# Projection-and-scoring phase: index heads, top-k rounds and projection units placed by estimated engine time, the DMA and Pool streams walking the same plan, and the round count handed on to attention

A Trainium2 kernel in raw Bass, reviewed for correctness before it was run.

## The reference

~~~python
import jax, jax.numpy as jnp
from jax import lax
import numpy as np
D_MODEL = 1024
BATCH = 1
SEQ = 1024
DEPTH = 2
DEC_BATCH = 8
DEC_SEQ = 16
PAST_LEN = 512
CHUNK = 64
N_MIXERS = 2
N_A = (DEPTH + 1) // 2
N_B = DEPTH // 2
A_HEADS = 16
A_KV_HEADS = 4
A_HEAD_DIM = D_MODEL // A_HEADS
A_GROUP = A_HEADS // A_KV_HEADS
IDX_HEADS = 8
IDX_DIM = 64
TOPK_MAX = 256
Q_BLOCK = 128
A_SPLITS = [A_HEADS * A_HEAD_DIM, A_KV_HEADS * A_HEAD_DIM, A_KV_HEADS * A_HEAD_DIM,
            IDX_HEADS * IDX_DIM, IDX_DIM, IDX_HEADS]
A_IN = sum(A_SPLITS)
GLA_HEADS = 4
GLA_DK = D_MODEL // 2 // GLA_HEADS
GLA_DV = D_MODEL // GLA_HEADS
GLA_RANK = 16
GLA_TAU = 16.0
GLA_CHUNK = 64
B_SPLITS = [GLA_HEADS * GLA_DK, GLA_HEADS * GLA_DK, GLA_HEADS * GLA_DV, D_MODEL, GLA_RANK]
B_IN = sum(B_SPLITS)
D_FF = 4 * D_MODEL
EPS = 1e-6
kernel_name = 'dsa_gla_streaming_encoder_step'
def rmsnorm(x, g):
    xf = x.astype(jnp.float32)
    y = xf * lax.rsqrt(jnp.mean(xf * xf, axis=-1, keepdims=True) + EPS)
    return (y * g.astype(jnp.float32)).astype(x.dtype)
def split_cols(h, sizes):
    offs = np.cumsum(sizes)[:-1].tolist()
    return jnp.split(h, offs, axis=-1)
def sq_relu_mlp(x, w_up, w_down):
    return jnp.square(jax.nn.relu(x @ w_up)) @ w_down
def dsa_project(x, w_in):
    B, T, _ = x.shape
    q, k, v, qi, ki, wt = split_cols(x @ w_in, A_SPLITS)
    return (q.reshape(B, T, A_KV_HEADS, A_GROUP, A_HEAD_DIM),
            k.reshape(B, T, A_KV_HEADS, A_HEAD_DIM),
            v.reshape(B, T, A_KV_HEADS, A_HEAD_DIM),
            qi.reshape(B, T, IDX_HEADS, IDX_DIM), ki, wt)
def dsa_attend(q, qi, wt, q_pos, k, v, ki, topk):
    L = k.shape[1]
    s = jnp.einsum('bqhd,bld->bqhl', qi, ki).astype(jnp.float32) * (IDX_DIM ** -0.5)
    w = wt.astype(jnp.float32) * (IDX_HEADS ** -0.5)
    score = jnp.einsum('bqhl,bqh->bql', jax.nn.relu(s), w)
    limit = (q_pos // CHUNK + 1) * CHUNK
    adm = jnp.arange(L)[None, :] < limit[:, None]
    score = jnp.where(adm[None], score, -jnp.inf)
    _, idx = lax.top_k(score, topk)
    valid = idx < limit[None, :, None]
    k_sel = jax.vmap(lambda kk, ii: kk[ii])(k, idx)
    v_sel = jax.vmap(lambda vv, ii: vv[ii])(v, idx)
    logits = jnp.einsum('bqhgd,bqjhd->bqhgj', q, k_sel).astype(jnp.float32) * (A_HEAD_DIM ** -0.5)
    logits = jnp.where(valid[:, :, None, None, :], logits, -jnp.inf)
    p = jax.nn.softmax(logits, axis=-1).astype(v.dtype)
    o = jnp.einsum('bqhgj,bqjhd->bqhgd', p, v_sel)
    return o.reshape(o.shape[0], o.shape[1], A_HEADS * A_HEAD_DIM)
def dsa_prompt(x, w_in, w_o):
    B, S, _ = x.shape
    q, k, v, qi, ki, wt = dsa_project(x, w_in)
    topk = min(TOPK_MAX, S // 4)
    nb = S // Q_BLOCK
    def blocks(a):
        return jnp.moveaxis(a.reshape((B, nb, Q_BLOCK) + a.shape[2:]), 1, 0)
    pos = jnp.arange(S, dtype=jnp.int32).reshape(nb, Q_BLOCK)
    o = lax.map(lambda a: dsa_attend(a[0], a[1], a[2], a[3], k, v, ki, topk),
                (blocks(q), blocks(qi), blocks(wt), pos))
    o = jnp.moveaxis(o, 0, 1).reshape(B, S, A_HEADS * A_HEAD_DIM)
    return o @ w_o, k, v, ki
def dsa_sample(x, c_k, c_v, c_ki, w_in, w_o):
    B, T, _ = x.shape
    q, k, v, qi, ki, wt = dsa_project(x, w_in)
    past = c_k.shape[1]
    k_all = jnp.concatenate([c_k.astype(k.dtype), k], axis=1)
    v_all = jnp.concatenate([c_v.astype(v.dtype), v], axis=1)
    ki_all = jnp.concatenate([c_ki.astype(ki.dtype), ki], axis=1)
    topk = min(TOPK_MAX, (past + T) // 4)
    pos = past + jnp.arange(T, dtype=jnp.int32)
    o = dsa_attend(q, qi, wt, pos, k_all, v_all, ki_all, topk)
    return o @ w_o, k, v, ki
def gla_project(x, w_in, w_a2, b_a):
    B, T, _ = x.shape
    q, k, v, g, a = split_cols(x @ w_in, B_SPLITS)
    la = jax.nn.log_sigmoid((a @ w_a2 + b_a).astype(jnp.float32)) / GLA_TAU
    shp = (B, T, GLA_HEADS, GLA_DK)
    return (q.reshape(shp).astype(jnp.float32) * (GLA_DK ** -0.5),
            k.reshape(shp).astype(jnp.float32),
            v.reshape(B, T, GLA_HEADS, GLA_DV).astype(jnp.float32),
            la.reshape(shp), g)
def gla_chunk(S0, q, k, v, la):
    C = q.shape[1]
    b = jnp.cumsum(la, axis=1)
    causal = jnp.tril(jnp.ones((C, C), dtype=bool))
    diff = b[:, :, None] - b[:, None, :]
    decay = jnp.exp(jnp.where(causal[None, :, :, None, None], diff, -jnp.inf))
    A = jnp.einsum('bthk,bshk,btshk->bhts', q, k, decay)
    o = (jnp.einsum('bthk,bhkv->bthv', q * jnp.exp(b), S0)
         + jnp.einsum('bhts,bshv->bthv', A, v))
    bC = b[:, -1]
    S1 = (jnp.exp(bC)[..., None] * S0
          + jnp.einsum('bshk,bshv->bhkv', k * jnp.exp(bC[:, None] - b), v))
    return S1, o
def gla_output(o, g, norm_g, w_o):
    B, T = o.shape[0], o.shape[1]
    o = rmsnorm(o, norm_g).reshape(B, T, GLA_HEADS * GLA_DV)
    o = o * jax.nn.silu(g.astype(jnp.float32))
    return o.astype(g.dtype) @ w_o
def gla_prompt(x, w_in, w_a2, b_a, norm_g, w_o):
    B, S, _ = x.shape
    q, k, v, la, g = gla_project(x, w_in, w_a2, b_a)
    n = S // GLA_CHUNK
    def chunks(a):
        return jnp.moveaxis(a.reshape((B, n, GLA_CHUNK) + a.shape[2:]), 1, 0)
    S0 = jnp.zeros((B, GLA_HEADS, GLA_DK, GLA_DV), jnp.float32)
    S_fin, o = lax.scan(lambda s, xs: gla_chunk(s, xs[0], xs[1], xs[2], xs[3]), S0,
                        (chunks(q), chunks(k), chunks(v), chunks(la)))
    o = jnp.moveaxis(o, 0, 1).reshape(B, S, GLA_HEADS, GLA_DV)
    return gla_output(o, g, norm_g, w_o), S_fin.astype(x.dtype)
def gla_sample(x, state, w_in, w_a2, b_a, norm_g, w_o):
    q, k, v, la, g = gla_project(x, w_in, w_a2, b_a)
    S1, o = gla_chunk(state.astype(jnp.float32), q, k, v, la)
    return gla_output(o, g, norm_g, w_o), S1.astype(x.dtype)
def setup_inputs(seed: int = 0) -> dict:
    key = jax.random.key(seed)
    ks = jax.random.split(key, 20)
    f32 = jnp.float32
    nrm = lambda k, shp, s: jax.random.normal(k, shp, f32) * s
    return {
        'x_prompt': nrm(ks[0], (BATCH, SEQ, D_MODEL), 1.0),
        'x_sample': nrm(ks[1], (DEC_BATCH, DEC_SEQ, D_MODEL), 1.0),
        'cache_k': nrm(ks[2], (N_A, DEC_BATCH, PAST_LEN, A_KV_HEADS, A_HEAD_DIM), 1.0),
        'cache_v': nrm(ks[3], (N_A, DEC_BATCH, PAST_LEN, A_KV_HEADS, A_HEAD_DIM), 1.0),
        'cache_kidx': nrm(ks[4], (N_A, DEC_BATCH, PAST_LEN, IDX_DIM), 1.0),
        'state_gla': nrm(ks[5], (N_B, DEC_BATCH, GLA_HEADS, GLA_DK, GLA_DV), 1.0),
        'norm_mix': 1.0 + nrm(ks[6], (DEPTH, D_MODEL), 0.01),
        'norm_ffn': 1.0 + nrm(ks[7], (DEPTH, D_MODEL), 0.01),
        'norm_final': 1.0 + nrm(ks[8], (D_MODEL,), 0.01),
        'a_w_in': nrm(ks[9], (N_A, D_MODEL, A_IN), D_MODEL ** -0.5),
        'a_w_o': nrm(ks[10], (N_A, A_HEADS * A_HEAD_DIM, D_MODEL), (A_HEADS * A_HEAD_DIM) ** -0.5),
        'b_w_in': nrm(ks[11], (N_B, D_MODEL, B_IN), D_MODEL ** -0.5),
        'b_w_a2': nrm(ks[12], (N_B, GLA_RANK, GLA_HEADS * GLA_DK), GLA_RANK ** -0.5),
        'b_b_a': nrm(ks[13], (N_B, GLA_HEADS * GLA_DK), 0.1),
        'b_norm': 1.0 + nrm(ks[14], (N_B, GLA_DV), 0.01),
        'b_w_o': nrm(ks[15], (N_B, GLA_HEADS * GLA_DV, D_MODEL), (GLA_HEADS * GLA_DV) ** -0.5),
        'ffn_w_up': nrm(ks[16], (DEPTH, D_MODEL, D_FF), D_MODEL ** -0.5),
        'ffn_w_down': nrm(ks[17], (DEPTH, D_FF, D_MODEL), D_FF ** -0.5),
    }
def reference(x_prompt, x_sample, cache_k, cache_v, cache_kidx, state_gla,
              norm_mix, norm_ffn, norm_final, a_w_in, a_w_o,
              b_w_in, b_w_a2, b_b_a, b_norm, b_w_o, ffn_w_up, ffn_w_down):
    hp, hs = x_prompt, x_sample
    kp_l, vp_l, ip_l, sp_l = [], [], [], []
    ks_l, vs_l, is_l, ss_l = [], [], [], []
    for i in range(DEPTH):
        j = i // N_MIXERS
        up = rmsnorm(hp, norm_mix[i])
        us = rmsnorm(hs, norm_mix[i])
        if i % N_MIXERS == 0:
            mp, k1, v1, i1 = dsa_prompt(up, a_w_in[j], a_w_o[j])
            ms, k2, v2, i2 = dsa_sample(us, cache_k[j], cache_v[j], cache_kidx[j], a_w_in[j], a_w_o[j])
            kp_l.append(k1); vp_l.append(v1); ip_l.append(i1)
            ks_l.append(k2); vs_l.append(v2); is_l.append(i2)
        else:
            mp, s1 = gla_prompt(up, b_w_in[j], b_w_a2[j], b_b_a[j], b_norm[j], b_w_o[j])
            ms, s2 = gla_sample(us, state_gla[j], b_w_in[j], b_w_a2[j], b_b_a[j], b_norm[j], b_w_o[j])
            sp_l.append(s1); ss_l.append(s2)
        hp = hp + mp
        hs = hs + ms
        hp = hp + sq_relu_mlp(rmsnorm(hp, norm_ffn[i]), ffn_w_up[i], ffn_w_down[i])
        hs = hs + sq_relu_mlp(rmsnorm(hs, norm_ffn[i]), ffn_w_up[i], ffn_w_down[i])
    y_prompt = rmsnorm(hp, norm_final)
    y_sample = rmsnorm(hs, norm_final)
    k_prompt = jnp.stack(kp_l)
    v_prompt = jnp.stack(vp_l)
    kidx_prompt = jnp.stack(ip_l)
    gla_prompt_state = jnp.stack(sp_l)
    k_sample = jnp.stack(ks_l)
    v_sample = jnp.stack(vs_l)
    kidx_sample = jnp.stack(is_l)
    gla_sample_state = jnp.stack(ss_l)
    return (y_prompt, y_sample, k_prompt, v_prompt, kidx_prompt, gla_prompt_state,
            k_sample, v_sample, kidx_sample, gla_sample_state)
_drawn_inputs = setup_inputs
def setup_inputs(seed=0):
    import zlib
    import numpy as np
    out = dict(_drawn_inputs(seed))
    spreads = {}
    factors = {}
    for name, (base, spread) in spreads.items():
        noise = np.random.default_rng([zlib.crc32(name.encode()), seed]).standard_normal(out[name].shape)
        drawn = base * np.exp(spread * noise) if base else spread * noise
        out[name] = __import__('jax').numpy.asarray(drawn.astype(out[name].dtype))
    for name, factor in factors.items():
        out[name] = (out[name] * factor).astype(out[name].dtype)
    return out
~~~

## The kernel before

This version passed the check below.

Parts that the change does not touch are left out, as marked.

~~~python
from contextlib import ExitStack
import numpy as np
import concourse.bass as bass
from concourse import mybir
F32 = mybir.dt.float32
F32R = mybir.dt.float32r
U32 = mybir.dt.uint32
ACT = mybir.ActivationFunctionType
ALU = mybir.AluOpType
AX = mybir.AxisListType
P = 128
D = 1024
KB = D // P
SEQ, DEC_B, DEC_T, PAST = 1024, 8, 16, 512
NT_P = SEQ // P
NT = NT_P + 1
TOK = NT * P
GRP = 3
NG = NT // GRP
GW = GRP * P
HEADS, KVH, HD = 16, 4, 64
IH, ID = 8, 64
TOPK_P, TOPK_S = 256, (PAST + DEC_T) // 4
CHUNK = 64
A_IN = HEADS * HD + 2 * KVH * HD + IH * ID + ID + IH
GH, DK, DV, RANK = 4, 128, 256, 16
TAU = 16.0
B_IN = 2 * GH * DK + GH * DV + D + RANK
FF = 4 * D
CW = 256
EPS = 1e-6
FILL = -3.0e38
MARK = -3.2e38
CUT = -3.1e38
NEG = -1.0e30
LEVELS = (64, 32, 16, 8, 4, 2, 1)
def bc(ap, n):
    return ap.rearrange("(a n) -> a n", a=1).broadcast_to([P, n])
class Block:
# ... lines 40 to 49 left out
    def sb(self, name, shape, dt=F32):
        return self.ctx.enter_context(self.nc.sbuf_tensor(f"{self.name}_{name}", shape, dt))
    def ps(self, name, shape, dt=F32):
        return self.ctx.enter_context(self.nc.psum_tensor(f"{self.name}_{name}", shape, dt))
    def sem(self, name):
        self.sems.append(self.nc.alloc_semaphore(f"{self.name}_{name}"))
        return self.sems[-1]
class Shared:
    def __init__(self, nc, ctx, name, ident):
        def sb(what, shape, dt=F32):
            return ctx.enter_context(nc.sbuf_tensor(f"{name}_{what}", shape, dt))
# ... lines 61 to 64 left out
class TokenStage:
    XS = 4
# ... lines 67 to 104 left out
    def act_sumsq(self, e, t):
        if self.normed:
# ... lines 107 to 109 left out
            e.activation(self.junk[:, :], self.tile(t), ACT.Square, accum_out=self.ss[:, t:t + 1])\
# ... lines 111 to 128 left out
    def dve_norm(self, e, t):
        if self.normed:
# ... lines 131 to 139 left out
            e.scalar_tensor_tensor(self.u[:, t % 2, :], self.tile(t), self.rstd[:, t:t + 1], self.g[:, :],
# ... lines 141 to 148 left out
    def pe_transpose(self, e, t):
# ... lines 150 to 153 left out
        src = self.u[:, t % 2, :] if self.normed else self.tile(t)
        for half in range(2):
# ... lines 156 to 160 left out
            mm.then_inc(self.t_done, 1)
    def sp_store(self, e, t):
        e.wait_ge(self.u_ready, t + 1)
        e.dma_start(self.y(t), self.u[:, t % 2, :]).then_inc(self.stored[t % 2], 16)
# ... lines 165 to 169 left out
TERMS = ((0, 0), (0, 1), (1, 0))
class Gemm:
    NB = 4
    def __init__(self, b, sh, chunks, preset, slot0=0, h=None, residual=None, next_w=None):
        self.b, self.sh, self.chunks, self.preset, self.h, self.residual = b, sh, chunks, preset, h, residual
        self.next_w, self.slot0 = next_w, slot0
        NB = self.NB
# ... lines 177 to 189 left out
        for ci, c in enumerate(chunks):
            M = c["w"].shape[1]
# ... lines 192 to 215 left out
    def loads_before(self, ci):
        return ci // 2 - (self.preset and ci % 2 == 0)
    def splits(self, ci):
        return ci + 1 - self.preset
    def sp_load_w(self, sp, ci):
        if ci > len(self.chunks) or (ci == len(self.chunks) and self.next_w is None):
            return
        src = self.next_w if ci == len(self.chunks) else self.chunks[ci]["w"]
        if ci >= 2 and self.splits(ci - 2) > 0:
            sp.wait_ge(self.wlo_done, self.splits(ci - 2))
        sp.dma_start(self.sh.raw[:, self.slot(ci), :, 0:self.width(ci)], src.rearrange("(k p) n -> p k n", p=P))\
            .then_inc(self.w_in[ci % 2], 16)
    def act_w_hi(self, act, ci):
        if ci > len(self.chunks) or (ci == len(self.chunks) and self.next_w is None):
            return
        M = self.width(ci)
        act.wait_ge(self.w_in[ci % 2], 16 * (self.loads_before(ci) + 1))
        if ci >= 2:
            act.wait_ge(self.unit_done, self.of[ci - 2][-1]["i"] + 1)
        act.activation(self.sh.whi[:, self.slot(ci), :, 0:M], self.sh.raw[:, self.slot(ci), :, 0:M], ACT.Copy).then_inc(self.whi_done, 1)
    def pool_w_lo(self, pool, ci):
        if ci > len(self.chunks) or (ci == len(self.chunks) and self.next_w is None):
            return
        M = self.width(ci)
        pool.wait_ge(self.whi_done, self.splits(ci))
        pool.tensor_tensor(self.sh.wlo[:, self.slot(ci), :, 0:M], self.sh.raw[:, self.slot(ci), :, 0:M],
                           self.sh.whi[:, self.slot(ci), :, 0:M].bitcast(F32), ALU.subtract).then_inc(self.wlo_done, 1)
    def sp_load_res(self, sp, u):
        if self.residual is not None:
# ... lines 245 to 247 left out
            sp.dma_start(self.res[:, u["i"] % self.NB, :], self.residual(u["t"])[:, c0:c0 + CW])\
                .then_inc(self.res_in[u["i"] % self.NB], 16)
    def sp_store(self, sp, u):
        if u["stores"]:
            sp.wait_ge(self.unit_out, u["i"] + 1)
# ... lines 253 to 267 left out
    def pe_unit(self, pe, u):
        i, NB = u["i"], self.NB
        if u is self.of[u["c"]][0] and self.splits(u["c"]) > 0:
            pe.wait_ge(self.wlo_done, self.splits(u["c"]))
        if i >= NB:
            pe.wait_ge(self.unit_out, i - NB + 1)
# ... lines 274 to 321 left out
def gemm_phase(nc, name, sh, chunks, preset=False, slot0=0, src_dram=None, gamma=None, residual=None, h=None, next_w=None,
               next_gamma=None, spill=()):
    with Block(nc, name) as b:
# ... lines 325 to 333 left out
        NCH = len(chunks)
# ... lines 335 to 337 left out
        with nc.Block() as block:
            @block.sync
            def _(sp):
# ... lines 341 to 361 left out
                if spill:
                    sp.wait_ge(spilled, 16 * len(spill))
            @block.scalar
            def _(act):
# ... lines 366 to 454 left out
def mlp_phase(nc, name, sh, h, w_up, w_down, next_gamma, next_w=None, y=None):
    NCH = FF // CW
    FB = CW // P
    UU = NG * FB
    DU = NT * (D // 512)
    with Block(nc, name) as b:
# ... lines 461 to 483 left out
        with nc.Block() as block:
# ... lines 485 to 493 left out
            def _(act):
                act.dma_start(up_raw, up_src(1)).then_inc(up_in, 16)
                def body(i, first, last):
                    act.wait_ge(dn_in, i * 16 + 16)
                    if not first:
# ... lines 499 to 534 left out
            def _(pool):
                def body(i, first, last):
                    pool.wait_ge(dn_hi_done, i + 1)
                    pool.tensor_tensor(dn_lo, dn_raw, dn_hi.bitcast(F32), ALU.subtract).then_inc(dn_lo_done, 1)
# ... lines 539 to 546 left out
            def _(pe):
                w_up_s, w_dn_s = (up_hi, up_lo), (dn_hi, dn_lo)
                x_s, hid_s = (sh.xhi, sh.xlo), (hid_hi, hid_lo)
                def body(i, first, last):
                    if not first:
                        pe.wait_ge(up_lo_done, i)
# ... lines 553 to 565 left out
                    for v in range(DU):
# ... lines 567 to 572 left out
                        for k in range(FB):
                            for a, c in TERMS:
                                mm = pe.matmul(dn_acc[:, v % 3, :], hid_s[c][:, k, t * P:(t + 1) * P],
                                               w_dn_s[a][:, k, half * 512:(half + 1) * 512],
                                               start=(n == 0), stop=(n == len(TERMS) * FB - 1))
                                n += 1
                        mm.then_inc(dn_done, 1)
# ... lines 580 to 586 left out
            def _(dve):
                def body(i, first, last):
                    for u in range(UU):
                        g, j = u // FB, u % FB
# ... lines 591 to 600 left out
                        cols = h[:, t, half * 512:(half + 1) * 512]
                        dve.wait_ge(dn_done, i * DU + (v + 1))
                        dve.tensor_tensor(cols, dn_acc[:, v % 3, :], cols, ALU.add).then_inc(added, 1)
                        if last and half == 1:
                            if t >= 1:
                                tail.dve_norm(dve, t - 1)
                            if t >= 2 and y is None:
                                tail.dve_lo(dve, t - 2)
                chunks_loop(dve, body)
                tail.dve_norm(dve, NT - 1)
                if y is None:
                    tail.dve_lo(dve, NT - 2)
                    tail.dve_lo(dve, NT - 1)
T0 = TOPK_P // P
ROUNDS = TOPK_P // 8
BEGUN = {NT_P - 3: 12}
SCORE_AT = {t: sum((i + 1) * P for i in range(T0, t)) for t in range(T0, NT_P + 1)}
def pieces(x, L):
    n = 1 if L <= 512 else 2
    return x[:, 0:n, 0:L // n] if len(x.shape) == 3 else x.rearrange("p (n c) -> p n c", n=n)
class Choice:
    def __init__(self, b, score, done=None):
        self.score, self.top8 = score, b.sb("top8", [P, 8])
        self.top8_done, self.replaced, self.bias_done = b.sem("top8_done"), b.sem("replaced"), b.sem("bias_done")
        self.rounds = 0
        self.done = dict(done or {})
    def scores(self, t):
        return self.score[:, SCORE_AT[t]:SCORE_AT[t] + (t + 1) * P]
    def dve_round(self, dve, t):
        r, sc = self.rounds, self.scores(t)
        if r >= 1:
            dve.wait_ge(self.replaced, r)
        dve.max(self.top8[:, :], sc).then_inc(self.top8_done, 1)
        dve.wait_ge(self.top8_done, r + 1)
        dve.match_replace(sc, self.top8[:, :], sc, MARK).then_inc(self.replaced, 1)
        self.rounds += 1
        self.done[t] = self.done.get(t, 0) + 1
        if self.done[t] == ROUNDS:
            dve.wait_ge(self.replaced, self.rounds)
            dve.tensor_scalar(sc, sc, CUT, NEG, ALU.is_gt, ALU.mult).then_inc(self.bias_done, 1)
def project_and_score_phase(nc, name, sh, chunks, preset, slot0, qiT, wt, ki_out, score):
    with Block(nc, name) as b:
        gm = Gemm(b, sh, chunks, preset, slot0)
        ch = Choice(b, score)
        kiin = b.sb("ki_in", [P, NT_P, 2, ID])
        ki_hi, ki_lo = b.sb("ki_hi", [P, SEQ], F32R), b.sb("ki_lo", [P, SEQ], F32R)
        q_in, q_split = b.sb("q_in", [P, 2, IH, P]), b.sb("q_split", [P, 2, IH, P], F32R)
        w_raw, w = b.sb("w_raw", [P, NT_P, IH]), b.sb("w", [P, NT_P, IH])
        RR = 3
        rl = b.sb("relu", [P, RR, SEQ])
        slot = b.ps("slot", [P, 2, 2, 512])
        ki_loaded, w_loaded = b.sem("ki_loaded"), b.sem("w_loaded")
        q_loaded = [b.sem("q_loaded0"), b.sem("q_loaded1")]
        q_hi_done, q_lo_done = b.sem("q_hi_done"), b.sem("q_lo_done")
        w_done, turned, ki_hi_done, ki_lo_done = b.sem("w_done"), b.sem("turned"), b.sem("ki_hi_done"), b.sem("ki_lo_done")
        dots_done, relu_done, scored, filled = b.sem("dots_done"), b.sem("relu_done"), b.sem("scored"), b.sem("filled")
        plan, units = [], list(gm.units)
        late = NT_P - 2
        for t in range(T0, NT_P):
            for ih in range(IH):
                plan.append(("index", t, ih))
                if t >= T0 + 2:
                    n = ROUNDS // IH if t - 2 not in BEGUN else BEGUN[t - 2] * (ih + 1) // IH - BEGUN[t - 2] * ih // IH
                    plan += [("round", t - 2, r) for r in range(n)]
                    for _ in range(1 if t < late or ih % 2 else 2):
                        if units:
                            plan.append(("unit", units.pop(0), 0))
        plan += [("unit", u, 0) for u in units]
        heads = [(t, ih) for kind, t, ih in plan if kind == "index"]
        with nc.Block() as block:
            @block.sync
            def _(sp):
                def load_q(t):
                    if t >= T0 + 2:
                        sp.wait_ge(q_hi_done, t - T0 - 1)
                        sp.wait_ge(q_lo_done, t - T0 - 1)
                    for r in range(2):
                        sp.dma_start(q_in[r * ID:(r + 1) * ID, t % 2, :, :],
                                     qiT[:, t * P:(t + 1) * P].rearrange("(h d) n -> d h n", d=ID))\
                            .then_inc(q_loaded[t % 2], 16)
                for r in range(2):
                    sp.dma_start(kiin[:, :, r, :], ki_out.rearrange("(t p) c -> p t c", p=P)).then_inc(ki_loaded, 16)
                load_q(T0)
                sp.dma_start(w_raw[:, :, :], wt[0:SEQ, :].rearrange("(t p) c -> p t c", p=P)).then_inc(w_loaded, 16)
                load_q(T0 + 1)
                if not preset:
                    gm.sp_load_w(sp, 0)
                gm.sp_load_w(sp, 1)
                for t in range(T0 + 2, NT_P):
                    load_q(t)
                    if t == T0 + 2:
                        gm.sp_load_w(sp, 2)
                for ci in range(len(chunks)):
                    if ci >= 1:
                        gm.sp_load_w(sp, ci + 2)
                    for u in gm.of[ci]:
                        gm.sp_store(sp, u)
                gm.sp_end(sp)
            @block.gpsimd
            def _(pool):
                def q_lo(t):
                    pool.wait_ge(q_hi_done, t - T0 + 1)
                    pool.tensor_tensor(q_split[ID:P, t % 2, :, :], q_in[ID:P, t % 2, :, :],
                                       q_split[ID:P, t % 2, :, :].bitcast(F32), ALU.subtract).then_inc(q_lo_done, 1)
                q_lo(T0)
                q_lo(T0 + 1)
                pool.wait_ge(q_lo_done, 2)
                if not preset:
                    gm.pool_w_lo(pool, 0)
                gm.pool_w_lo(pool, 1)
                pool.wait_ge(gm.wlo_done, gm.splits(1))
                for t in range(T0 + 2, NT_P):
                    q_lo(t)
                pool.wait_ge(q_lo_done, NT_P - T0)
                for ci in range(2, len(chunks) + 1):
                    gm.pool_w_lo(pool, ci)
            @block.tensor
            def _(pe):
                pe.wait_ge(ki_loaded, 32)
                for r in range(2):
                    for c in range(4):
                        mm = pe.transpose(slot[:, r, 0, c * P:(c + 1) * P],
                                          kiin[:, 4 * r + c, :, :].rearrange("p r d -> p (r d)"), sh.ident[:, :])
                    mm.then_inc(turned, 1)
                pe.wait_ge(ki_lo_done, 2)
                n = 0
                for kind, t, ih in plan:
                    if kind == "unit":
                        gm.pe_unit(pe, t)
                    elif kind == "index":
                        if ih == 0:
                            pe.wait_ge(q_lo_done, t - T0 + 1)
                        if n >= 2:
                            pe.wait_ge(relu_done, n - 1)
                        L = (t + 1) * P
                        k = 1 if L <= 512 else 2
                        for j in range(k):
                            cols = slice(j * L // k, (j + 1) * L // k)
                            for x, keys in enumerate((ki_hi, ki_lo)):
                                mm = pe.matmul(slot[:, n % 2, j, 0:L // k], q_split[:, t % 2, ih, :], keys[:, cols],
                                               start=(x == 0), stop=(x == 1))
                        mm.then_inc(dots_done, 1)
                        n += 1
            @block.scalar
            def _(act):
                def q_hi(t):
                    act.wait_ge(q_loaded[t % 2], 32 * ((t - T0) // 2 + 1))
                    if t >= T0 + 2:
                        act.wait_ge(dots_done, IH * (t - T0 - 1))
                    act.activation(q_split[:, t % 2, :, :], q_in[:, t % 2, :, :], ACT.Copy).then_inc(q_hi_done, 1)
                for r in range(2):
                    act.wait_ge(turned, r + 1)
                    act.activation(ki_hi[:, r * 512:(r + 1) * 512], slot[:, r, 0, :], ACT.Copy).then_inc(ki_hi_done, 1)
                q_hi(T0)
                q_hi(T0 + 1)
                if not preset:
# ... lines 757 to 759 left out
                for kind, t, ih in plan:
# ... lines 761 to 764 left out
                    elif kind == "index":
                        L = (t + 1) * P
# ... lines 767 to 771 left out
                        n += 1
                        if ih == IH - 1 and t + 2 < NT_P:
                            q_hi(t + 2)
            @block.vector
            def _(dve):
                dve.wait_ge(w_loaded, 16)
                dve.tensor_scalar(w[:, :, :], w_raw[:, :, :], IH ** -0.5, None, ALU.mult).then_inc(w_done, 1)
                for r in range(2):
                    dve.wait_ge(ki_hi_done, r + 1)
# ... lines 781 to 784 left out
                n = 0
                for kind, t, x in plan:
                    if kind == "index":
                        sc, L = ch.scores(t), (t + 1) * P
                        dve.wait_ge(relu_done, n + 1)
                        if x == 0:
                            dve.tensor_scalar(sc, rl[:, n % RR, 0:L], w[:, t, 0:1], None, ALU.mult).then_inc(scored, 1)
                        else:
                            dve.wait_ge(scored, n)
                            dve.scalar_tensor_tensor(sc, rl[:, n % RR, 0:L], w[:, t, x:x + 1], sc, ALU.mult, ALU.add)\
                                .then_inc(scored, 1)
                        n += 1
                        if x == IH - 1:
                            dve.wait_ge(scored, n)
                            dve.memset(sc[0:CHUNK, L - CHUNK:L], FILL).then_inc(filled, 1)
                    elif kind == "round":
                        if t not in ch.done:
                            dve.wait_ge(filled, t - T0 + 1)
                        ch.dve_round(dve, t)
def attention_phase(nc, name, ident, qT, k_out, v_out, score, cache_k, cache_v, k_new, v_new, s_bias, o):
    SAMPLE = NT_P
    ORDER = [SAMPLE, 4, 3, 5, 6, 2, 1, 7, 0]
    PROMPT = [t for t in ORDER if t != SAMPLE]
    GH4 = HEADS // KVH
    PAIRS, PB, L_S = KVH // 2, PAST // P, PAST + DEC_T
    assert DEC_B * PAIRS == HEADS
    SR = 3
    N = NT * HEADS
    tile_at = lambda n: ORDER[n // HEADS]
    start_of = {t: HEADS * i for i, t in enumerate(ORDER)}
    prompt_no = {t: i for i, t in enumerate(PROMPT)}
    length = lambda n: L_S if tile_at(n) == SAMPLE else (tile_at(n) + 1) * P
    stream = lambda n: ((n - start_of[SAMPLE]) // PAIRS, n % PAIRS)
    key_bank, bank_of, banks = {}, {}, 0
    for n in range(-1, N + 2):
        if n + 1 < N and tile_at(n + 1) == SAMPLE:
            key_bank[n + 1] = banks
            banks += 1
        if n >= 2:
            nb = -(-length(n - 2) // (4 * P))
            bank_of[n - 2] = list(range(banks, banks + nb))
            banks += nb
    def outs(g):
        first = start_of[SAMPLE] // GH4
        return g + max(0, min(g - first, HEADS // GH4))
    STORES = lambda t: PAIRS * 2 * GH4 if t == SAMPLE else 1
    def stored_before(i):
        return 16 * sum(STORES(ORDER[j]) for j in range(i % 2, i, 2))
    left = [t for t in range(NT_P - 3, NT_P) for _ in range(ROUNDS - BEGUN.get(t, 0))]
    late = sorted(set(left))
    rounds_at, slack = [], 0.0
    for n in range(N):
        t = tile_at(n)
        slack += 2.2 if t == SAMPLE else 0.33 * (t + 1) - 0.25
        now = []
        while left and len(now) < 4 and n < start_of[left[0]] and (
                slack > 0 or left.count(left[0]) > 3 * (start_of[left[0]] - 1 - n)):
            slack -= 0.27 * (left[0] + 1) + 0.1
            now.append(left.pop(0))
        rounds_at.append(now)
    assert not left
    with Block(nc, name) as b:
        ch = Choice(b, score, BEGUN)
        kin = b.sb("k_in", [P, NT_P, KVH, HD])
        twice = b.sb("k_twice", [P, 2, KVH, 2, HD])
        vin = b.sb("v_in", [P, NT_P, KVH * HD])
        k_hi, k_lo = b.sb("k_hi", [P, KVH, SEQ], F32R), b.sb("k_lo", [P, KVH, SEQ], F32R)
        q_in, q_split = b.sb("q_in", [P, 2, HEADS, P]), b.sb("q_split", [P, 2, HEADS, P], F32R)
        q_s = b.sb("q_streams", [P, PAIRS, DEC_B, P])
        ck, cv = b.sb("cached_k", [P, SR, PB, KVH * HD]), b.sb("cached_v", [P, SR, PB, KVH * HD])
        nk, nkT = b.sb("new_k", [P, KVH * HD]), b.sb("new_kT", [P, PAIRS, P])
        nv, ckT = b.sb("new_v", [DEC_T, DEC_B, KVH * HD]), b.sb("cached_kT", [P, 2, PAST])
        open_ = b.sb("open", [P, T0, T0 * P])
        LR = 4
        lg = b.sb("logits", [P, LR, SEQ])
        probs_T = b.sb("probs_T", [P, 2, SEQ])
        nm = b.sb("neg_max", [P, 4])
        den, rden = b.sb("den", [P, 4, GH4]), b.sb("rden", [P, 2, GH4])
# ... lines 863 to 869 left out
        ck_in, cv_in = ([b.sem(f"{what}_in{i}") for i in range(SR)] for what in ("ck", "cv"))
        q_hi_done, q_lo_done = b.sem("q_hi_done"), b.sem("q_lo_done")
        k_doubled, k_turned, k_hi_done, k_lo_done = b.sem("k_doubled"), b.sem("k_turned"), b.sem("k_hi_done"), b.sem("k_lo_done")
        opened = b.sem("opened")
# ... lines 874 to 877 left out
        with nc.Block() as block:
            @block.sync
            def _(sp):
                def load_q(x):
                    t = PROMPT[x]
                    if x >= 2:
                        sp.wait_ge(q_hi_done, x - 1)
                        sp.wait_ge(q_lo_done, x - 1)
                    for r in range(2):
                        sp.dma_start(q_in[r * HD:(r + 1) * HD, x % 2, :, :],
                                     qT[:, t * P:(t + 1) * P].rearrange("(h d) n -> d h n", d=HD))\
                            .then_inc(q_loaded[x % 2], 16)
                def load_stream(s):
                    last = start_of[SAMPLE] + (s - SR + 1) * PAIRS - 1
                    if s >= SR:
                        sp.wait_ge(turned, key_bank[last] + 1)
                    sp.dma_start(ck[:, s % SR, :, :], cache_k[s].rearrange("(k p) c -> p k c", p=P)).then_inc(ck_in[s % SR], 16)
                    if s >= SR:
                        sp.wait_ge(pv_done, last + 1)
                    sp.dma_start(cv[:, s % SR, :, :], cache_v[s].rearrange("(k p) c -> p k c", p=P)).then_inc(cv_in[s % SR], 16)
                sp.dma_start(kin[:, :, :, :].rearrange("p t v d -> p t (v d)"), k_out.rearrange("(t p) c -> p t c", p=P))\
                    .then_inc(k_loaded, 16)
                sp.dma_start(nk[:, :], k_new).then_inc(new_in, 16)
                sp.dma_start(nv[:, :, :], v_new.rearrange("(b t) c -> t b c", t=DEC_T)).then_inc(new_in, 16)
                load_stream(0)
                sp.wait_ge(qs_zero, 1)
                for v in range(KVH):
                    for g in range(GH4):
                        r0, c0 = (v * GH4 + g) * HD, (v % 2) * HD + g * DEC_T
                        sp.dma_start(q_s[(v % 2) * HD:(v % 2 + 1) * HD, v // 2, :, c0:c0 + DEC_T],
                                     qT[r0:r0 + HD, SEQ:TOK].rearrange("d (b t) -> d b t", t=DEC_T)).then_inc(qs_in, 16)
                load_stream(1)
                load_q(0)
                load_stream(2)
                sp.dma_start(vin[:, :, :], v_out.rearrange("(t p) c -> p t c", p=P)).then_inc(v_loaded, 16)
                load_q(1)
                for s in range(SR, DEC_B):
# ... lines 915 to 932 left out
            def _(pool):
# ... lines 934 to 936 left out
                for t in range(T0):
                    pool.memset(open_[0:CHUNK, t, (t + 1) * P - CHUNK:(t + 1) * P], NEG).then_inc(opened, 1)
                pool.wait_ge(opened, 1 + T0)
                for x in range(NT_P):
                    pool.wait_ge(q_hi_done, x + 1)
                    pool.tensor_tensor(q_split[HD:P, x % 2, :, :], q_in[HD:P, x % 2, :, :],
                                       q_split[HD:P, x % 2, :, :].bitcast(F32), ALU.subtract).then_inc(q_lo_done, 1)
            @block.tensor
            def _(pe):
# ... lines 946 to 969 left out
                def logits(n):
# ... lines 971 to 973 left out
                    if t == SAMPLE:
                        s, pair = stream(n)
                        pe.wait_ge(turned_out, key_bank[n] + 1)
                        H = L // 2
# ... lines 978 to 981 left out
                    else:
                        x, k = prompt_no[t], 1 if L <= 512 else 2
                        if hd == 0:
                            pe.wait_ge(q_lo_done, x + 1)
                        for j in range(k):
                            cols = slice(j * L // k, (j + 1) * L // k)
# ... lines 988 to 1079 left out
            def _(dve):
# ... lines 1081 to 1111 left out
                for n in range(N + 4):
                    if n < N:
                        t, L = tile_at(n), length(n)
                        dve.wait_ge(qk_done, n + 1)
                        if n == start_of[t] and t < T0:
                            dve.wait_ge(opened, 1 + T0)
                        if n == start_of[t] and t in late:
                            dve.wait_ge(ch.bias_done, late.index(t) + 1)
                        if n >= LR:
                            dve.wait_ge(turned, bank_of[n - LR][-1] + 1)
# ... lines 1122 to 1130 left out
def sample_choice_phase(nc, name, ident, qiT, wt, cache_ki, ki_new, same_frame, bias):
    L = PAST + DEC_T
    PB = PAST // P
    with Block(nc, name) as b:
# ... lines 1135 to 1140 left out
        PAD = (-TOPK_S) % 8
# ... lines 1142 to 1153 left out
        with nc.Block() as block:
            @block.sync
            def _(sp):
# ... lines 1157 to 1159 left out
                for hh in range(IH):
                    sp.dma_start(qi[:, :, hh, :],
                                 qiT[hh * ID:(hh + 1) * ID, SEQ:TOK].rearrange("d (b t) -> d b t", t=DEC_T)).then_inc(idx_in, 16)
                for hh in range(IH):
                    sp.dma_start(w_raw[hh * DEC_T:(hh + 1) * DEC_T, :],
                                 wt[SEQ:TOK, hh:hh + 1].rearrange("(b t) a -> t (b a)", t=DEC_T),
                                 allow_slow_non_contiguous=True).then_inc(w_in, 16)
                sp.dma_start(frame_of[:, :, :], same_frame[0]).then_inc(w_in, 16)
                sp.dma_start(rows_of[:, :, :], same_frame[1]).then_inc(rows_in, 16)
            @block.gpsimd
            def _(pool):
                pool.memset(score[:, L:L + PAD], -FILL).then_inc(pad_done, 1)
            IDX = 16 * (1 + DEC_B + IH)
            @block.tensor
            def _(pe):
                pe.wait_ge(idx_in, IDX)
                pe.transpose(psN[0:ID, 0:P], nki[:, :], ident[:, :]).then_inc(turned, 1)
                def turn_ki(s):
                    if s >= 2:
# ... lines 1179 to 1234 left out
            def _(dve):
                dve.wait_ge(w_in, 16 * (IH + 1))
                dve.tensor_scalar(w[:, :], w_raw[:, :], IH ** -0.5, None, ALU.mult).then_inc(w_done, 1)
                dve.wait_ge(w_done, 1)
                for s in range(DEC_B):
# ... lines 1240 to 1243 left out
                dve.wait_ge(summed, DEC_B)
                dve.tensor_copy(score[:, 0:L], slot[:, 1, :, :].rearrange("p j n -> p (j n)")[:, 0:L]).then_inc(score_out, 1)
                dve.wait_ge(score_out, 1)
                dve.wait_ge(pad_done, 1)
                for r in range((TOPK_S + PAD) // 8):
                    if r >= 1:
                        dve.wait_ge(replaced, r)
                    dve.max(top8[:, :], score[:, :]).then_inc(top8_done, 1)
                    dve.wait_ge(top8_done, r + 1)
                    dve.match_replace(score[:, :], top8[:, :], score[:, :], MARK).then_inc(replaced, 1)
                dve.wait_ge(replaced, (TOPK_S + PAD) // 8)
                dve.tensor_scalar(score[:, 0:L], score[:, 0:L], CUT, NEG, ALU.is_gt, ALU.mult).then_inc(bias_done, 1)
def same_frame_table():
    m = np.zeros((2, P, DEC_B, P), np.float32)
# ... lines 1258 to 1263 left out
def project_and_level_phase(nc, name, sh, chunks, slot0, qT, kT, aT, w_a2, b_a, masks, starts, ends, A_d, qe_d, kdT_d):
    HW = GH * P
    NL = len(LEVELS)
    XR = 3
    with Block(nc, name) as b:
# ... lines 1269 to 1275 left out
        X, A = b.sb("X", [P, XR, HW]), b.sb("A", [P, 2, HW])
        e_b, d_end, e_end = b.sb("e_b", [P, HW]), b.sb("d_end", [P, HW]), b.sb("e_end", [P, HW])
        qe, kd, kdT = b.sb("qe", [P, 2, HW]), b.sb("kd", [P, HW]), b.sb("kdT", [P, 2, HW])
        G = b.ps("G", [P, 2, 512])
# ... lines 1280 to 1300 left out
        def step(*what):
            plan.append(what)
        def unit():
            if units:
                step("unit", units.pop(0))
# ... lines 1306 to 1332 left out
        with nc.Block() as block:
            @block.sync
            def _(sp):
                def load(t):
# ... lines 1337 to 1340 left out
                    if t >= 2:
# ... lines 1342 to 1344 left out
                        sp.wait_ge(g_done, g_no[t - 2, NL] + 1)
                    sp.dma_start(q[:, i, :, :], qT[:, cols].rearrange("(h p) n -> p h n", p=P)).then_inc(in_qk[i], 16)
                    sp.dma_start(k[:, i, :, :], kT[:, cols].rearrange("(h p) n -> p h n", p=P)).then_inc(in_qk[i], 16)
                sp.dma_start(wa[0:RANK, :], w_a2).then_inc(wa_in, 16)
# ... lines 1349 to 1538 left out
def state_phase(nc, name, A_d, qe_d, kdT_d, v, g, ends, b_norm, state, stream_of, o, prompt_state, sample_state):
    HW = GH * P
    R = 3
# ... lines 1542 to 1739 left out
def encoder(nc, x_prompt, x_sample, cache_k, cache_v, cache_kidx, state_gla, norm_mix, norm_ffn, norm_final,
# ... lines 1741 to 1752 left out
    def dram(name, rows, cols):
        return nc.dram_tensor(name, (rows, cols), F32, kind="Internal").ap()
# ... lines 1755 to 1765 left out
    def both(f, g):
        return lambda u: f(u) + g(u)
    def chunk(w, c0, n, form, op, out):
        return dict(w=w[:, c0:c0 + n], form=form, op=op, out=out)
    with ExitStack() as ctx:
        ident = ctx.enter_context(nc.sbuf_tensor("ident", [P, P], F32))
        ident_in = ctx.enter_context(nc.semaphore("ident_in"))
        with nc.Block() as block:
            @block.sync
            def _(sp):
                sp.dma_start(ident[:, :], ident_table).then_inc(ident_in, 16)
                sp.wait_ge(ident_in, 16)
        tile_of = lambda d: (lambda t: d[t * P:(t + 1) * P, :])
        QW, KW, IW = HEADS * HD, KVH * HD, IH * ID
        w0 = a_w_in[0]
        tail = A_IN - CW
        first = [chunk(w0, tail, CW, "N", "copy",
                       both(to_N(either(ki_p, ki_s), 0, ID, CW - IH - ID), to_N(tile_of(wt), 0, IH, CW - IH)))]
        first += [chunk(w0, QW + 2 * KW + c, CW, "T", "copy", to_T(qiT, c)) for c in range(0, IW, CW)]
        rest = [chunk(w0, QW, CW, "N", "copy", to_N(either(k_p, k_s))),
                chunk(w0, QW + KW, CW, "N", "copy", to_N(either(v_p, v_s)))]
        rest += [chunk(w0, c, CW, "T", HD ** -0.5, to_T(qT, c)) for c in range(0, QW, CW)]
        with ExitStack() as scope:
            score = scope.enter_context(nc.sbuf_tensor("score", [P, SCORE_AT[NT_P]], F32))
            s_bias = scope.enter_context(nc.sbuf_tensor("s_bias", [P, DEC_B, PAST + DEC_T], F32))
            with ExitStack() as inner:
                sh = Shared(nc, inner, "proj0", ident)
                gemm_phase(nc, "proj0a", sh, first, src_dram=either(xp, xs), gamma=norm_mix[0], next_w=rest[0]["w"])
                sample_choice_phase(nc, "schoice", ident, qiT, wt, cache_kidx[0], ki_s, same_frame, s_bias)
                project_and_score_phase(nc, "proj0b", sh, rest, True, len(first) % 2, qiT, wt, ki_p, score)
            attention_phase(nc, "att", ident, qT, k_p, v_p, score, c_k, c_v, k_s, v_s, s_bias, o)
        w1 = b_w_in[0]
        HK = GH * DK
        first = [chunk(w1, c, CW, "T", DK ** -0.5, to_T(gq, c)) for c in range(0, HK, CW)]
        first += [chunk(w1, HK + c, CW, "T", "copy", to_T(gk, c)) for c in range(0, HK, CW)]
        first += [chunk(w1, 2 * HK + 2 * D, RANK, "T", "copy", to_T(ga, 0))]
        rest = [chunk(w1, 2 * HK + c, CW, "N", "copy", to_N(tile_of(gv), c)) for c in range(0, D, CW)]
        rest += [chunk(w1, 2 * HK + D + c, CW, "N", "copy", to_N(tile_of(gg), c)) for c in range(0, D, CW)]
        with ExitStack() as gla:
            ends = gla.enter_context(nc.sbuf_tensor("ends", [P, GH * (NT_P + DEC_B)], F32))
            with ExitStack() as scope:
                sh = Shared(nc, scope, "mid", ident)
                with ExitStack() as inner:
                    h = inner.enter_context(nc.sbuf_tensor("h0", [P, NT, D], F32))
                    gemm_phase(nc, "out0", sh, [chunk(a_w_o[0], c, CW, "N", "resid", None) for c in range(0, D, CW)],
                               src_dram=tile_of(o), residual=either(xp, xs), h=h, next_w=ffn_w_up[0][:, 0:CW],
                               next_gamma=norm_ffn[0])
                    mlp_phase(nc, "mlp0", sh, h, ffn_w_up[0], ffn_w_down[0], norm_mix[1], next_w=first[0]["w"])
                    gemm_phase(nc, "proj1a", sh, first, preset=True, next_w=rest[0]["w"],
                               spill=[(tile_of(hd)(t), h[:, t, :]) for t in range(NT)])
                project_and_level_phase(nc, "proj1b", sh, rest, len(first) % 2, gq, gk, ga, b_w_a2[0], b_b_a[0],
                                        masks, starts, ends, A_d, qe_d, kdT_d)
            state_phase(nc, "state", A_d, qe_d, kdT_d, gv, gg, ends, b_norm[0], state_gla[0], stream_of, go,
                        gla_prompt[0, 0], gla_sample[0])
        with ExitStack() as scope:
            sh = Shared(nc, scope, "end", ident)
            h = scope.enter_context(nc.sbuf_tensor("h1", [P, NT, D], F32))
            gemm_phase(nc, "out1", sh, [chunk(b_w_o[0], c, CW, "N", "resid", None) for c in range(0, D, CW)],
# ... lines 1824 to 1826 left out
INPUTS = ["x_prompt", "x_sample", "cache_k", "cache_v", "cache_kidx", "state_gla", "norm_mix", "norm_ffn",
          "norm_final", "a_w_in", "a_w_o", "b_w_in", "b_w_a2", "b_b_a", "b_norm", "b_w_o", "ffn_w_up", "ffn_w_down"]
OUTPUTS = [(1, SEQ, D), (DEC_B, DEC_T, D), (1, 1, SEQ, KVH, HD), (1, 1, SEQ, KVH, HD), (1, 1, SEQ, ID),
           (1, 1, GH, DK, DV), (1, DEC_B, DEC_T, KVH, HD), (1, DEC_B, DEC_T, KVH, HD), (1, DEC_B, DEC_T, ID),
           (1, DEC_B, GH, DK, DV)]
def kernel(**inputs):
# ... lines 1833 to 1839 left out
    args = [nc.dram_tensor(name, a.shape, mybir.dt.from_np(a.dtype), kind="ExternalInput").ap()
            for name, a in feed.items()]
    args += [nc.dram_tensor(f"out_{i}", shape, F32, kind="ExternalOutput").ap() for i, shape in enumerate(OUTPUTS)]
# ... lines 1843 to 1846 left out
~~~

## The change

The fixed interleaving of indexer heads, top-k rounds and projection units becomes a greedy plan. Running estimates of PE and DVE time decide when the next round or matmul unit is emitted, so projection work starts during the first scored tile instead of two tiles later. The SP and Pool streams now follow that plan, so query loads, weight loads, weight splits and stores come in the order in which PE and ACT need them. The phase returns how many rounds each tile received, and attention finishes the rest in place of the fixed `BEGUN` table.

~~~diff
--- before.py
+++ after.py
@@ -612,9 +612,9 @@
                     tail.dve_lo(dve, NT - 2)
                     tail.dve_lo(dve, NT - 1)
 T0 = TOPK_P // P
 ROUNDS = TOPK_P // 8
-BEGUN = {NT_P - 3: 12}
+LEAD = 1.0
 SCORE_AT = {t: sum((i + 1) * P for i in range(T0, t)) for t in range(T0, NT_P + 1)}
 def pieces(x, L):
     n = 1 if L <= 512 else 2
     return x[:, 0:n, 0:L // n] if len(x.shape) == 3 else x.rearrange("p (n c) -> p n c", n=n)
@@ -654,20 +654,27 @@
         q_hi_done, q_lo_done = b.sem("q_hi_done"), b.sem("q_lo_done")
         w_done, turned, ki_hi_done, ki_lo_done = b.sem("w_done"), b.sem("turned"), b.sem("ki_hi_done"), b.sem("ki_lo_done")
         dots_done, relu_done, scored, filled = b.sem("dots_done"), b.sem("relu_done"), b.sem("scored"), b.sem("filled")
         plan, units = [], list(gm.units)
-        late = NT_P - 2
+        rounds = [t for t in range(T0, NT_P) for _ in range(ROUNDS)]
+        pe_time = dve_time = 0.0
+        def round_of(t):
+            plan.append(("round", t, 0))
+            return 0.27 * (t + 1) + 0.15
         for t in range(T0, NT_P):
             for ih in range(IH):
                 plan.append(("index", t, ih))
-                if t >= T0 + 2:
-                    n = ROUNDS // IH if t - 2 not in BEGUN else BEGUN[t - 2] * (ih + 1) // IH - BEGUN[t - 2] * ih // IH
-                    plan += [("round", t - 2, r) for r in range(n)]
-                    for _ in range(1 if t < late or ih % 2 else 2):
-                        if units:
-                            plan.append(("unit", units.pop(0), 0))
-        plan += [("unit", u, 0) for u in units]
-        heads = [(t, ih) for kind, t, ih in plan if kind == "index"]
+                pe_time, dve_time = pe_time + 0.11 * (t + 1), dve_time + 0.14 * (t + 1)
+                while dve_time < pe_time + LEAD and rounds[0] < t:
+                    dve_time += round_of(rounds.pop(0))
+                while units and pe_time < dve_time:
+                    pe_time += 2.8 if units[0]["form"] == "N" else 3.9
+                    plan.append(("unit", units.pop(0), 0))
+        while units:
+            pe_time += 2.8 if units[0]["form"] == "N" else 3.9
+            plan.append(("unit", units.pop(0), 0))
+            while dve_time < pe_time and rounds:
+                dve_time += round_of(rounds.pop(0))
         with nc.Block() as block:
             @block.sync
             def _(sp):
                 def load_q(t):
@@ -685,17 +692,15 @@
                 load_q(T0 + 1)
                 if not preset:
                     gm.sp_load_w(sp, 0)
                 gm.sp_load_w(sp, 1)
-                for t in range(T0 + 2, NT_P):
-                    load_q(t)
-                    if t == T0 + 2:
-                        gm.sp_load_w(sp, 2)
-                for ci in range(len(chunks)):
-                    if ci >= 1:
-                        gm.sp_load_w(sp, ci + 2)
-                    for u in gm.of[ci]:
-                        gm.sp_store(sp, u)
+                for kind, t, ih in plan:
+                    if kind == "index" and ih == 0 and t + 2 < NT_P:
+                        load_q(t + 2)
+                    elif kind == "unit":
+                        if t is gm.of[t["c"]][0]:
+                            gm.sp_load_w(sp, t["c"] + 2)
+                        gm.sp_store(sp, t)
                 gm.sp_end(sp)
             @block.gpsimd
             def _(pool):
                 def q_lo(t):
@@ -707,14 +712,17 @@
                 pool.wait_ge(q_lo_done, 2)
                 if not preset:
                     gm.pool_w_lo(pool, 0)
                 gm.pool_w_lo(pool, 1)
-                pool.wait_ge(gm.wlo_done, gm.splits(1))
-                for t in range(T0 + 2, NT_P):
-                    q_lo(t)
-                pool.wait_ge(q_lo_done, NT_P - T0)
-                for ci in range(2, len(chunks) + 1):
-                    gm.pool_w_lo(pool, ci)
+                splits = 1
+                for kind, t, ih in plan:
+                    if kind == "index" and ih == IH - 1 and t + 2 < NT_P:
+                        pool.wait_ge(gm.wlo_done, gm.splits(splits))
+                        q_lo(t + 2)
+                        pool.wait_ge(q_lo_done, t + 2 - T0 + 1)
+                    elif kind == "unit" and t is gm.of[t["c"]][-1] and t["c"] + 2 < len(chunks):
+                        splits = t["c"] + 2
+                        gm.pool_w_lo(pool, splits)
             @block.tensor
             def _(pe):
                 pe.wait_ge(ki_loaded, 32)
                 for r in range(2):
@@ -800,9 +808,10 @@
                     elif kind == "round":
                         if t not in ch.done:
                             dve.wait_ge(filled, t - T0 + 1)
                         ch.dve_round(dve, t)
-def attention_phase(nc, name, ident, qT, k_out, v_out, score, cache_k, cache_v, k_new, v_new, s_bias, o):
+        return ch.done
+def attention_phase(nc, name, ident, qT, k_out, v_out, score, cache_k, cache_v, k_new, v_new, s_bias, o, begun):
     SAMPLE = NT_P
     ORDER = [SAMPLE, 4, 3, 5, 6, 2, 1, 7, 0]
     PROMPT = [t for t in ORDER if t != SAMPLE]
     GH4 = HEADS // KVH
@@ -829,9 +838,9 @@
         return g + max(0, min(g - first, HEADS // GH4))
     STORES = lambda t: PAIRS * 2 * GH4 if t == SAMPLE else 1
     def stored_before(i):
         return 16 * sum(STORES(ORDER[j]) for j in range(i % 2, i, 2))
-    left = [t for t in range(NT_P - 3, NT_P) for _ in range(ROUNDS - BEGUN.get(t, 0))]
+    left = [t for t in range(T0, NT_P) for _ in range(ROUNDS - begun.get(t, 0))]
     late = sorted(set(left))
     rounds_at, slack = [], 0.0
     for n in range(N):
         t = tile_at(n)
@@ -843,9 +852,9 @@
             now.append(left.pop(0))
         rounds_at.append(now)
     assert not left
     with Block(nc, name) as b:
-        ch = Choice(b, score, BEGUN)
+        ch = Choice(b, score, begun)
         kin = b.sb("k_in", [P, NT_P, KVH, HD])
         twice = b.sb("k_twice", [P, 2, KVH, 2, HD])
         vin = b.sb("v_in", [P, NT_P, KVH * HD])
         k_hi, k_lo = b.sb("k_hi", [P, KVH, SEQ], F32R), b.sb("k_lo", [P, KVH, SEQ], F32R)
@@ -1791,10 +1800,10 @@
             with ExitStack() as inner:
                 sh = Shared(nc, inner, "proj0", ident)
                 gemm_phase(nc, "proj0a", sh, first, src_dram=either(xp, xs), gamma=norm_mix[0], next_w=rest[0]["w"])
                 sample_choice_phase(nc, "schoice", ident, qiT, wt, cache_kidx[0], ki_s, same_frame, s_bias)
-                project_and_score_phase(nc, "proj0b", sh, rest, True, len(first) % 2, qiT, wt, ki_p, score)
-            attention_phase(nc, "att", ident, qT, k_p, v_p, score, c_k, c_v, k_s, v_s, s_bias, o)
+                begun = project_and_score_phase(nc, "proj0b", sh, rest, True, len(first) % 2, qiT, wt, ki_p, score)
+            attention_phase(nc, "att", ident, qT, k_p, v_p, score, c_k, c_v, k_s, v_s, s_bias, o, begun)
         w1 = b_w_in[0]
         HK = GH * DK
         first = [chunk(w1, c, CW, "T", DK ** -0.5, to_T(gq, c)) for c in range(0, HK, CW)]
         first += [chunk(w1, HK + c, CW, "T", "copy", to_T(gk, c)) for c in range(0, HK, CW)]
~~~

## The check

The check is the build for the chip, then a run in the instruction-level simulator with its race detector on. The run must end, and the outputs must be finite and agree with the reference within bounds. The ways it can end:

A. it passes
B. a data race: two accesses to the same memory (SBUF, PSUM or DRAM) that nothing orders, a PSUM bank conflict among them
C. a semaphore race: a wait that different increments can meet, or an increment or clear that is not ordered with a wait and can change what the wait sees
D. deadlock or hang: instructions wait on each other for ever, whether the build finds the cycle, the simulator stops, or the run times out
E. NaN or inf turns up in an output or on the way
F. wrong values: finite, but they differ from the reference by more than the check allows
G. a read of memory that was never written or still holds another tile's data, or an access out of bounds
H. the build refuses the kernel: no space, an operand or instruction that the hardware rules do not allow, or a check of the builder such as low-precision accumulation
I. the chip stops the program with an error

## The review, before the run

**The plan in numbers.** N chunks are taken as 9 units and T chunks as 6, so six chunks give 42 units. The old pacing of 8+8+12+12 plus two left over fits that count.
- Unit 0 follows index (2,0), and unit 8 (last of chunk 0) follows (3,7). Unit 17 follows (5,0), unit 23 follows (5,6), unit 29 follows (6,4), and unit 41 falls in the tail.
- Rounds finish tiles 2, 3 and 4 and give tile 5 eleven, so `begun` is {2:32, 3:32, 4:32, 5:11}.
- `rounds[0] < t` cannot index an empty list, because tile 7's rounds are never popped inside the index loop.

**Deadlock, the first risk, since SP now mixes loads with blocking stores.** Each wait was checked to refer to an earlier plan position, or to an engine earlier at the same position.
- SP at index (t,0): `load_q(t + 2)` needs t-1 counts of `q_hi_done` and `q_lo_done`. Those come from ACT and Pool at (t-2,7) or from the prologue.
- SP at the first unit of chunk c: `sp_load_w(c+2)` waits for `wlo_done >= splits(c)`, which Pool raises at the last unit of c-2. For c=0 `splits` is 0; the raw slot was consumed in the earlier phase.
- SP store i waits for `unit_out` of the same unit, and no earlier ACT work needs a later SP item.
- Pool at the last unit of c: `pool_w_lo(c+2)` waits for `whi_done`. ACT must raise it once PE has finished chunk c, and its weight load was issued at that chunk's first unit.
- Pool at (5,7): unit 23 has already set `splits` to 4, so it waits for `wlo_done >= 4` before `q_lo(7)`. PE needs `q_lo(7)` only at (7,0).
- PE at index (t,0) needs `q_lo_done >= t-1`, produced at (t-2,7) or in the prologue.

Plan order is therefore a valid topological order.

**Buffer reuse.**
- `q_in`: `load_q` waits for both readers, ACT and Pool.
- `q_split`: `q_hi(t+2)` waits for `dots_done >= 8*(t-1)`, which covers all of tile t's matmuls. `q_lo` follows through `q_hi_done`.
- `raw`: overwritten after `wlo_done`, which follows both readers.
- `whi` and `wlo`: ACT waits for `unit_done` of the chunk two back, and Pool follows through `whi_done`.
- `rl`, `slot` and the output stages keep their own counts and order.

**Semaphores.**
- `w_in[1]` carries chunks 1, 3, 5 and `w_in[0]` carries 2, 4. Each later load waits for the split of its predecessor, so no two loads are in flight on one semaphore.
- `q_loaded` has the same property from one `load_q` to the next; the two transfers of one `load_q` share a semaphore, and ACT waits for the full 32.
- Pool still separates its two kinds of work: `pool.wait_ge(gm.wlo_done, ...)` before `q_lo`, and `pool.wait_ge(q_lo_done, ...)` after it.

**DVE order.** Tile 2's rounds start after index (3,0) with `filled` at 1. Tile 3's start at (4,3) with 2. Tile 4's start after (5,7) with 4 issued and 3 required. Tile 5's start at (7,4) with 5 issued and 4 required. The increments come from one in-order engine, and the old plan also let a later one be outstanding. Score regions are disjoint between tiles, and `top8` is still guarded by `replaced`.

**Hand-over to attention.** `return ch.done` runs after the inner block closes. `left` becomes 21, 32 and 32 rounds for tiles 5, 6 and 7, with starts at 48, 64 and 112. Slack covers tiles 5 and 6. Tile 7 gets about two dozen by slack and the rest through the `3 * (start - 1 - n)` clause, so `assert not left` holds. `late` is [5, 6, 7], which matches the order of `bias_done`.

**Numerics and space.** Every tile still gets 32 rounds and one bias conversion. No tile, bank or dtype changes.

**Least trusted.** `units[0]["form"]` assumes unit dictionaries carry that key, and their construction is not shown. The removed `heads` and `BEGUN` must have no hidden use. The ACT lines that split weights are also hidden; the pairing with `unit_done` forces them to the end of a chunk, and four omitted lines fit that exactly.

A 88%, B 2%, C 2%, D 3%, E 0.5%, F 1%, G 0.5%, H 2.5%, I 0.5%.

Forecast: A.

## The result

The version passed the check.

## An earlier try

An earlier version of this change deadlocked:

~~~text
DeadlockException: Deadlock detected!
simulate(): machine quiescent with 44 timeline(s) still parked — deadlock:
  core 0 I-1443: parked on SemWait { wait: SyncWait { sync_type: semaphore, id: 122, ant_name: Some("proj0b_q_hi_done"), wait_mode: sem_ge_imm, wait_value: Some(4), wait_reg: None }, receive_overhead_ns: 0 }
  core 0 I-1553: parked on SemWait { wait: SyncWait { sync_type: semaphore, id: 122, ant_name: Some("proj0b_q_hi_done"), wait_mode: sem_ge_imm, wait_value: Some(4), wait_reg: None }, receive_overhead_ns: 35 }
  core 0 I-1555: parked on DeviceAcquire { device: Engine { engine: Pool, component: WAIT_STAGE }, role: OTHER, parts: DeviceParts { mask: 65535, mode: 0 } }
  core 0 I-1557: parked on DeviceAcquire { device: Engine { engine: Pool, component: WAIT_STAGE }, role: OTHER, parts: DeviceParts { mask: 65535, mode: 0 } }
  core 0 I-1559: parked on DeviceAcquire { device: Engine { engine: Pool, component: WAIT_STAGE }, role: OTHER, parts: DeviceParts { mask: 65535, mode: 0 } }
  core 0 I-1793: parked on DeviceAcquire { device: Engine { engine: PE, component: WAIT_STAGE }, role: OTHER, parts: DeviceParts { mask: 65535, mode: 0 } }
[cut]
~~~

From that version to this one:

~~~diff
--- before.py
+++ after.py
@@ -687,46 +687,47 @@
                             .then_inc(q_loaded[t % 2], 16)
                 for r in range(2):
                     sp.dma_start(kiin[:, :, r, :], ki_out.rearrange("(t p) c -> p t c", p=P)).then_inc(ki_loaded, 16)
                 load_q(T0)
                 sp.dma_start(w_raw[:, :, :], wt[0:SEQ, :].rearrange("(t p) c -> p t c", p=P)).then_inc(w_loaded, 16)
                 load_q(T0 + 1)
                 if not preset:
                     gm.sp_load_w(sp, 0)
                 gm.sp_load_w(sp, 1)
-                for t in range(T0 + 2, NT_P):
-                    load_q(t)
-                    if t == T0 + 2:
-                        gm.sp_load_w(sp, 2)
-                for ci in range(len(chunks)):
-                    if ci >= 1:
-                        gm.sp_load_w(sp, ci + 2)
-                    for u in gm.of[ci]:
-                        gm.sp_store(sp, u)
+                for kind, t, ih in plan:
+                    if kind == "index" and ih == 0 and t + 2 < NT_P:
+                        load_q(t + 2)
+                    elif kind == "unit":
+                        if t is gm.of[t["c"]][0]:
+                            gm.sp_load_w(sp, t["c"] + 2)
+                        gm.sp_store(sp, t)
                 gm.sp_end(sp)
             @block.gpsimd
             def _(pool):
                 def q_lo(t):
                     pool.wait_ge(q_hi_done, t - T0 + 1)
                     pool.tensor_tensor(q_split[ID:P, t % 2, :, :], q_in[ID:P, t % 2, :, :],
                                        q_split[ID:P, t % 2, :, :].bitcast(F32), ALU.subtract).then_inc(q_lo_done, 1)
                 q_lo(T0)
                 q_lo(T0 + 1)
                 pool.wait_ge(q_lo_done, 2)
                 if not preset:
                     gm.pool_w_lo(pool, 0)
                 gm.pool_w_lo(pool, 1)
-                pool.wait_ge(gm.wlo_done, gm.splits(1))
-                for t in range(T0 + 2, NT_P):
-                    q_lo(t)
-                pool.wait_ge(q_lo_done, NT_P - T0)
-                for ci in range(2, len(chunks) + 1):
-                    gm.pool_w_lo(pool, ci)
+                splits = 1
+                for kind, t, ih in plan:
+                    if kind == "index" and ih == IH - 1 and t + 2 < NT_P:
+                        pool.wait_ge(gm.wlo_done, gm.splits(splits))
+                        q_lo(t + 2)
+                        pool.wait_ge(q_lo_done, t + 2 - T0 + 1)
+                    elif kind == "unit" and t is gm.of[t["c"]][-1] and t["c"] + 2 < len(chunks):
+                        splits = t["c"] + 2
+                        gm.pool_w_lo(pool, splits)
             @block.tensor
             def _(pe):
                 pe.wait_ge(ki_loaded, 32)
                 for r in range(2):
                     for c in range(4):
                         mm = pe.transpose(slot[:, r, 0, c * P:(c + 1) * P],
                                           kiin[:, 4 * r + c, :, :].rearrange("p r d -> p (r d)"), sh.ident[:, :])
                     mm.then_inc(turned, 1)
                 pe.wait_ge(ki_lo_done, 2)
~~~

## Why

**The earlier try decides the main point.** It used the same new plan but kept the old SP and Pool streams, and it deadlocked. The only difference from the version that passed is that both streams now walk `plan`.

Two parked waits name `proj0b_q_hi_done` with `wait_value: Some(4)`. Two waits in the code have that count:
- SP in `load_q(7)`, where `t - T0 - 1` is 4.
- Pool in `q_lo(5)`, where `t - T0 + 1` is 4. The parked Pool instructions fit this.

The fourth increment is ACT's `q_hi(5)`, which follows index (3,7).

Code order in the earlier try:
- **SP:** `load_q(4)`, weight load 2, `load_q(5)` to `load_q(7)`, and only then the first `gm.sp_store`.
- **ACT:** the plan, in which unit 0 follows index (2,0), unit 4 follows (3,3), and units 0 to 7 all precede (3,7). These positions come from the cost constants.

SP's `load_q(7)` therefore waited for ACT's `q_hi(5)`, and ACT had units 0 to 7 in front of that. With `NB = 4`, a later unit can leave its accumulator only if an output slot is free, and a slot is freed by a store that SP had placed behind `load_q(7)`. That closes the cycle. The output-slot wait lies in lines left out, so this last link is inferred.

The kernel before escaped because its units started at index (4,0), after `q_hi(5)`.

**Why the new SP order holds.** `load_q(7)` is issued at index (5,0). By then the stores of units 0 to 16 stand earlier in SP's stream, and `q_hi(5)` stands earlier in ACT's.

**Why the Pool order had to move too (not run alone).** Assume nine units per "N" chunk and six per "T" chunk. Chunk 2 then starts at unit 18, before index (5,7). PE's first unit there needs `wlo_done` at 2. The old Pool stream put that split after `q_lo(7)`, which needs `q_hi(7)`, and ACT issues `q_hi(7)` after (5,7). This would be a second cycle, later than the reported one. In the old plan unit 18 fell in tile 6, so the old order was legal there.

**Pool now.** `gm.pool_w_lo(pool, splits)` stands at the last unit of the chunk two back. ACT's split needs exactly that unit's `unit_done`. `pool.wait_ge(gm.wlo_done, gm.splits(splits))` names the latest split already issued, never a later one. Had `splits` been set one chunk ahead, Pool would wait on its own later instruction (not run).

**Buffers.**
- `load_q` waits for both `q_hi_done` and `q_lo_done` before it overwrites a `q_in` slot.
- From chunk 3 on, `sp_load_w` waits for `wlo_done` of the chunk two back, which used the raw slot. For chunk 2 `splits(0)` is 0 and there is no wait: chunk 0 is preset, so its split belongs to the earlier phase. From chunk 2 on, `act_w_hi` waits for `unit_done` of the chunk two back.
- Moving `load_q` and `sp_load_w` to plan positions kept the waits inside them and changed when they are reached. Pool's two standalone waits around the old `q_lo` loop became a pair of waits around each `q_lo`.

**Hand-over.** `return ch.done` gives attention the counts that were really emitted. `left` takes `ROUNDS - begun.get(t, 0)` for every tile from `T0` on, so each of these tiles totals 32 rounds and `dve_round` converts it once. Keeping a fixed `BEGUN` of 12 while the plan emitted another number would give a wrong number of selections (not run). `assert not left` catches unplaced rounds at build time.

**Not settled.** The log is cut, so 38 of the 44 parked timelines are unseen. No run shown changed only SP or only Pool. No time is shown, so whether the estimates make the phase faster is open.

## On a chip

The pass leaves open real DMA and Pool timing. The page "DMA: Bandwidth & Descriptors" of the Trainium skill says only the full count means the data has landed; by the code, `load_q` puts two transfers on one `q_loaded` semaphore and ACT waits for the full 32 per use. Nothing shown measures this version on a chip, and the plan's cost constants decide the order of the work and how many rounds this phase emits, so the waits have to be rechecked against the plan when the constants change.

## The review in hindsight

The review was right. The step that decided it was to put SP, ACT, Pool and PE on one plan and check that "each wait was checked to refer to an earlier plan position, or to an engine earlier at the same position". It did this with counted positions, such as unit 8 after (3,7) and unit 23 after (5,6). The earlier try failed in just this respect: SP's stores stood behind `load_q(7)` while the plan put units in front of `q_hi(5)`.

One statement went further than the visible code: "no earlier ACT work needs a later SP item". It depends on the output-slot and ACT unit lines, which are left out. Recomputing the old SP order against the new plan would have shown why this dependence is the sensitive one.

There is one small slip. The review says Pool raises `splits(c)` "at the last unit of c-2", but for chunk 1 the count comes from `gm.pool_w_lo(pool, 1)` in the prologue. The conclusion is unaffected.

## What to carry to other kernels

When the order of work changes on one engine, rewrite or recheck every other in-order stream that feeds or drains it, the DMA issuer included. A load that waits for a reader must not stand in front of the stores which that reader's earlier work needs. List each wait with the plan position of its increment: the old SP order escaped this cycle because units began after the query split it waited for. Where one phase starts work that the next one finishes, pass on the emitted count instead of a fixed table.
